# A change to a kernel

A Trainium2 kernel in raw Bass. Each change is traced through the code before it is run; then its result is given, and at the end why.

## The inputs

From the reference program:

~~~python
D_MODEL = 1024
BATCH = 1
SEQ = 512
DEPTH = 2
A_HEADS = 4
A_DK = 64
A_DV = 64
B_HEADS = 8
B_GROUPS = 2
B_HPG = B_HEADS // B_GROUPS
B_DH = 64
C_HEADS = 4
C_DH = 64
MIX_WIDTH = A_HEADS * A_DV + B_HEADS * B_DH + C_HEADS * C_DH
D_FF = 4 * D_MODEL
ROPE_THETA = 500000.0
ROT_DIM = B_DH // 4
EPS = 1e-6
NEG_BIG = -1e30
POS_BIG = 1e30
TINY = 1e-30
HGRN_CHUNK = 64
CMP_BLOCK = 32
CMP_STRIDE = 16
CMP_HIDDEN = 128
SEL_BLOCK = 64
SEL_TOPK = 16
WINDOW = 512
NSA_QBLOCK = 64
FOX_QBLOCK = 128
IN_SPLIT = (
    A_HEADS * A_DK, A_HEADS * A_DK, A_HEADS * A_DV, A_HEADS * A_DV,
    B_HEADS * B_DH,
    B_GROUPS * B_DH, B_GROUPS * B_DH,
    B_GROUPS * B_DH, B_GROUPS * B_DH,
    B_GROUPS * B_DH, B_GROUPS * B_DH,
    3 * B_HEADS,
    C_HEADS * C_DH, C_HEADS * C_DH, C_HEADS * C_DH, C_HEADS,
)
IN_WIDTH = sum(IN_SPLIT)
GRID_W = 64
Q_BLOCK = 128
A_HEAD_DIM = 64
A_ROT = A_HEAD_DIM // 4
A_Q = A_HEADS * 2 * A_HEAD_DIM
A_K = A_HEADS * 2 * A_HEAD_DIM
B_NOPE = 64
def setup_inputs(seed=0):
    out = dict(first_inputs(seed))
    for name, value in second_inputs(seed + 1).items():
        if name != "x":
            out[name + "_2"] = value
    return out
def setup_inputs(seed=0):
    import zlib
    import numpy as np
    out = dict(_drawn_inputs(seed))
    spreads = {}
    factors = {'hgrn_lb_logits': 2.873,
     'hgrn_onorm_g': 4.092,
     'nsa_qn_g': 8.0,
     'nsa_kn_g': 8.0,
     'nsa_cmp_pos': 5.445,
     'fox_qn_g': 5.579,
     'fox_kn_g': 6.067,
     'fox_fb': 27.41,
     'even_lam_q1_2': 7.242,
     'even_lam_k1_2': 8.0,
     'even_lam_q2_2': 8.0,
     'even_lam_k2_2': 6.391,
     'even_subln_g_2': 33.202,
     'even_q_norm_g_2': 8.0,
     'even_w_uq_2': 2.927,
     'even_kv_norm_g_2': 8.0,
     'odd_rel_bias_2': 43.86,
     'b_router_group_2': 6.918,
     'b_router_expert_2': 20.98}
    for name, (base, spread) in spreads.items():
        noise = np.random.default_rng([zlib.crc32(name.encode()), seed]).standard_normal(out[name].shape)
        drawn = base * np.exp(spread * noise) if base else spread * noise
        out[name] = jnp.asarray(drawn.astype(out[name].dtype))
    for name, factor in factors.items():
        out[name] = (out[name] * factor).astype(out[name].dtype)
    return out
~~~

## The kernel

This version passes the check below. Parts that the changes do not touch are left out, as marked.

~~~python
import math
from contextlib import ExitStack
import concourse.bass as bass
from concourse import mybir
F32 = mybir.dt.float32
F32R = mybir.dt.float32r
U32 = mybir.dt.uint32
ALU = mybir.AluOpType
ACT = mybir.ActivationFunctionType
AX = mybir.AxisListType
ADD, SUB, MUL, MAX, MIN = ALU.add, ALU.subtract, ALU.mult, ALU.max, ALU.min
NEG = -1e30
TINY = 1e-30
BOUND = 1e38
S, D = 512, 1024
# ... lines 16 to 78 left out
        self.h, self.step, self.n, self.at = handle, step, 0, {}
    def __call__(self, *key):
        self.n += self.step
        self.at[key] = self.n
# ... lines 83 to 101 left out
        self.S, self.real, self.e, self.seen = S, real, Null(), {}
# ... lines 103 to 105 left out
    def wait_ge(self, name, *key):
        sig = self.S[name]
        if self.counting:
            return
        value = sig.at[key]
        if self.seen.get(name, 0) < value:
            self.seen[name] = value
            self.real.wait_ge(sig.h, value)
    def wait_any(self, names, *key):
        if self.counting:
            return
        have = [n for n in names if key in self.S[n].at]
        assert have, (names, key)
        for n in have:
            self.wait_ge(n, *key)
    def then(self, name, inst, *key):
        key = key or ("step", self.S[name].n)
        inst.then_inc(*self.S[name](*key))
        self.wait_ge(name, *key)
# ... lines 125 to 131 left out
def bc(ap, axis, n):
# ... lines 133 to 135 left out
    return a.broadcast_to(sh)
# ... lines 137 to 146 left out
class Kern:
# ... lines 148 to 151 left out
        at = (nc.sbuf_base + 31) // 32 * 32
        ctx.enter_context(nc.sbuf_tensor("arena", [128, self.total], F32))
        self.mem = nc.alloc_sbuf_tensor_at("mem", [128, self.total], F32, offset=at)
        self.at, self.rounded = at, {}
# ... lines 156 to 159 left out
        self.S = Sigs(nc, ctx)
# ... lines 161 to 164 left out
    def m(self, off, n, parts=128, p0=0):
        assert off + n <= self.total, (off, n)
        return self.mem[p0:p0 + parts, off:off + n]
    def r(self, off, n):
        assert off + n <= self.total and n <= 4096, (off, n)
        if (off, n) not in self.rounded:
            self.rounded[off, n] = self.nc.alloc_sbuf_tensor_at(f"r{off}_{n}", [128, n], F32R,
# ... lines 172 to 183 left out
    def layout(self):
# ... lines 185 to 187 left out
        self.slots = [self.alloc(4096) for _ in range(3)]
# ... lines 189 to 238 left out
        self.chunks, self.where, self.before, self.freed = weight_chunks(self.A), {}, {}, {}
        held, order, at, even = {}, list(self.slots), 0, 0
# ... lines 241 to 346 left out
        self.K, self.S, self.name, self.prev = K, K.S, name, prev.name if prev else None
# ... lines 348 to 363 left out
        K = self.K
# ... lines 365 to 373 left out
        K, S = self.K, self.S
# ... lines 375 to 393 left out
    S, v = K.S, dve.e
# ... lines 395 to 408 left out
    def __init__(self, K, name, prev, lo, src=None, hi=None, first=4, ready=None):
# ... lines 410 to 412 left out
        K = self.K
# ... lines 414 to 451 left out
        self.k, self.at, self.stride = k, at, stride or n
        self.mode, self.n, self.chunk, self.hi, self.lo = mode, n, chunk, hi, lo
        self.group, self.first, self.last, self.acts, self.dves, self.gain = group, first, last, acts, dves, gain
class Dense(Stage):
    DEPTH = 4
    BANKS = ("dn_ev_a", "dn_ev_v")
    def __init__(self, K, name, prev, jobs, turn=None):
# ... lines 459 to 462 left out
        K = self.K
# ... lines 464 to 470 left out
        K = self.K
        job, kk = self.plan[i]
        o = K.spare + 1024 * ((self.p0 + i) % 4)
        n, at = job.n, job.at + kk * job.stride
# ... lines 475 to 494 left out
    def product(self, pe, i, j):
        job, kk = self.plan[i]
        _, wh, wl = self.piece(i)
# ... lines 498 to 544 left out
    def high(self, act, i):
        job, kk = self.plan[i]
        w, wh, _ = self.piece(i)
# ... lines 548 to 596 left out
        K = self.K
# ... lines 598 to 606 left out
def adds(K, n, alpha=None, factor=None):
# ... lines 608 to 620 left out
    S, e = K.S, (act or dve).e
# ... lines 622 to 687 left out
def ropes(dve, name, x, half, cs, scratch, *key):
    e, (p, t, n, _) = dve.e, x.shape
# ... lines 690 to 703 left out
class Mixer(Dense):
# ... lines 705 to 726 left out
        K, F = self.K, self.F
# ... lines 728 to 740 left out
        K, S, l = self.K, self.S, self.F.l
# ... lines 742 to 756 left out
        S = self.S
# ... lines 758 to 841 left out
        K, S, sid = self.K, self.S, self.name
# ... lines 843 to 853 left out
        K, S, sid, v = self.K, self.S, self.name, dve.e
# ... lines 855 to 865 left out
        K, S, sid = self.K, self.S, self.name
# ... lines 867 to 872 left out
        F, S = self.F, self.S
# ... lines 874 to 879 left out
        F, S, v = self.F, self.S, dve.e
# ... lines 881 to 887 left out
        F, K, v = self.F, self.K, dve.e
# ... lines 889 to 902 left out
        F, K, S, sid = self.F, self.K, self.S, self.name
# ... lines 904 to 929 left out
        F, K, S, sid, v = self.F, self.K, self.S, self.name, dve.e
# ... lines 931 to 945 left out
        F, K, S, sid = self.F, self.K, self.S, self.name
# ... lines 947 to 953 left out
        F, K, S, sid = self.F, self.K, self.S, self.name
# ... lines 955 to 968 left out
        F, S, sid, v = self.F, self.S, self.name, dve.e
# ... lines 970 to 983 left out
    def pool(self, pool):
        F, S, sid, v = self.F, self.S, self.name, pool.e
# ... lines 986 to 990 left out
        for lev in range(1, 9):
# ... lines 992 to 998 left out
            right = P2[:, :, 1, L - 1:L].broadcast_to([128, nb, L])
            left = P2[:, :, 0, L - 1:L].broadcast_to([128, nb, L])
            pool.then("hg_up", v.tensor_tensor(S2[:, :, 0, :], S2[:, :, 0, :], right, MUL))
            v.tensor_tensor(P2[:, :, 1, :], P2[:, :, 1, :], left, MUL).then_inc(*S["hg_ps"](sid, lev + 1))
    def finish_act(self, act):
# ... lines 1004 to 1006 left out
        for _ in head_norm(self.K, act, None, "ho", (self.name,), *self.result()):
            yield
    def result(self):
        K, F = self.K, self.F
        return (F.O.rearrange("p (n d) -> p n d", n=16), 16, 64, K.g[F.l]["hgrn_onorm_g"],
                self.osq.rearrange("p (n d) -> p n d", n=16), K.small[:, 32:48])
    def finish_dve(self, dve):
        K, F, S, sid, v, g = self.K, self.F, self.S, self.name, dve.e, self.G
# ... lines 1015 to 1022 left out
        for _ in norm:
# ... lines 1024 to 1034 left out
        K, F = self.K, self.F
# ... lines 1036 to 1039 left out
        S, (x, sq, ss) = self.S, self.keys()
# ... lines 1041 to 1049 left out
        K, S, l, v, (x, sq, ss) = self.K, self.S, self.F.l, dve.e, self.keys()
# ... lines 1051 to 1071 left out
    def unit(self, k, what):
        K, F = self.K, self.F
        t, c, n, gn, roped, _ = what
# ... lines 1075 to 1077 left out
    def norms(self, act, dve):
        K, units, going = self.K, self.units(), []
        eng = act or dve
        for k in range(len(units) + 1):
# ... lines 1082 to 1088 left out
            if k:
                for _ in going[k - 1]:
# ... lines 1091 to 1098 left out
        K, F, S, l = self.K, self.F, self.S, self.F.l
# ... lines 1100 to 1141 left out
        K, F, S, l = self.K, self.F, self.S, self.F.l
# ... lines 1143 to 1163 left out
        K, F, S, l, v = self.K, self.F, self.S, self.F.l, dve.e
# ... lines 1165 to 1217 left out
        S, l, v = self.S, self.F.l, dve.e
# ... lines 1219 to 1231 left out
class Causal(Stage):
    UNITS, AHEAD = 20, 5
# ... lines 1234 to 1238 left out
        self.F, self.M = F, M
        super().__init__(K, name, prev)
    def setup(self):
        K, F, W, H = self.K, self.F, self.F.W, self.K.HTo
# ... lines 1243 to 1264 left out
        self.M.osq = K.m(W, 1024)
        self.M.G = K.m(W + 1024, 1024).rearrange("p (t n) -> p t n", t=4)
        self.added = [n for n in range(self.UNITS) if not self.direct(n)]
# ... lines 1268 to 1270 left out
        for n in range(self.UNITS):
# ... lines 1272 to 1276 left out
        K.frees(("hold", F.l), "cz_b", self.name, self.UNITS - 1, 2)
    def batch(self, n):
        return (n + 2) // 4
    def closes(self, n):
        return n + 1 < self.UNITS and self.batch(n) < self.batch(n + 1)
    def ebuf(self, n):
        return n % 2 if n < 4 else 2 + n % 3
    def levels(self, n):
        return (4, 5) if n == 0 else (n + self.AHEAD,) if n + self.AHEAD < self.UNITS else ()
# ... lines 1286 to 1328 left out
    def pe_level(self, pe, n, p):
        K, S, sid = self.K, self.S, self.name
        kq, kk, q1, k1, _, _ = self.unit(n)
# ... lines 1332 to 1344 left out
    def pe_rows(self, pe, b):
        S, sid = self.S, self.name
        bank = self.claim(pe, ("m", b))
        for n in range(self.UNITS):
# ... lines 1349 to 1354 left out
    def pe_scores(self, pe, n, p):
        K, S, sid = self.K, self.S, self.name
        _, kk, q1, k1, k2, _ = self.unit(n)
        b = self.batch(n)
        pe.wait_ge("cz_row", sid, "m", b)
        pe.wait_ge("cz_dup", sid, *kk, "low", 1)
        if n:
            pe.wait_ge("cz_e", sid, n - 1, p)
        bank, row = K.bank[p], self.MR[b % 2]
        for j, c in (((0, 0),), ((1, 0), (3, 384)), ((2, 0),))[p]:
            qs, ks = slice(128 * j, 512), slice(128 * j, 128 * j + 128)
            out = bank[:, c:c + 512 - 128 * j]
            pe.e.matmul(out, k1[:, ks], q1[:, qs], start=True, stop=False)
            pe.e.matmul(out, k2[:, ks], q1[:, qs], start=False, stop=False)
            pe.e.matmul(out, self.sel[(n + 2) % 4], row[:, qs], start=False, stop=False)
            r = pe.e.matmul(bank[:, c:c + 128], self.identr, self.maskk, start=False, stop=True)
        r.then_inc(*S["cz_b"](sid, n, p))
    def pe_values(self, pe, n, t):
        S, sid = self.S, self.name
        slot, e = self.unit(n)[5], self.ebuf(n)
        if t == 0 and n >= 2:
            pe.wait_ge("cz_out", sid, n - 2)
        blocks = ((0, self.EX[e], 128 * t), (1, self.EY[e], 128 * t - 128), (2, self.EZ[e], 128 * t - 256),
                  (3, self.EY[e], 384))
        for j, src, c in blocks[0:t + 1]:
            pe.wait_ge("cz_e", sid, n, (0, 1, 2, 1)[j])
            r = pe.e.matmul(self.result(n)[:, 65 * t:65 * t + 65], src[:, c:c + 128], self.F.V[:, j, slot, :],
                            start=j == 0, stop=j == t)
        if t == 3:
            r.then_inc(*S["cz_pv"](sid, n))
# ... lines 1385 to 1387 left out
        S, sid, KC = self.S, self.name, self.F.KC
# ... lines 1389 to 1396 left out
        K, S, sid = self.K, self.S, self.name
# ... lines 1398 to 1405 left out
        S, sid = self.S, self.name
# ... lines 1407 to 1420 left out
        K, F, S, sid = self.K, self.F, self.S, self.name
# ... lines 1422 to 1428 left out
    def pe(self, pe):
        K, S, sid = self.K, self.S, self.name
# ... lines 1431 to 1441 left out
        for n in range(self.UNITS + 1):
            now, old, new = n < self.UNITS, n > 0, self.levels(n) if n < self.UNITS else ()
# ... lines 1444 to 1448 left out
            if now:
                for p in range(3):
                    self.pe_scores(pe, n, p)
            if old:
                for t in range(4):
                    self.pe_values(pe, n - 1, t)
# ... lines 1455 to 1472 left out
        sid, q = self.name, key[0] in ("q", "fq")
# ... lines 1474 to 1484 left out
    def act_exp(self, act, n):
        S, sid, e = self.S, self.name, self.ebuf(n)
        before = [m for m in range(n) if self.ebuf(m) == e]
# ... lines 1488 to 1501 left out
        F, S, sid = self.F, self.S, self.name
# ... lines 1503 to 1511 left out
    def act(self, act):
        S, sid = self.S, self.name
# ... lines 1514 to 1519 left out
        for n in range(self.UNITS):
# ... lines 1521 to 1540 left out
        sid, (his, los), ps = self.name, self.targets(key), self.ring(key)
# ... lines 1542 to 1550 left out
        S, sid, b, i = self.S, self.name, self.batch(n), (n + 2) % 4
# ... lines 1552 to 1563 left out
        F, S, sid, v = self.F, self.S, self.name, dve.e
# ... lines 1565 to 1582 left out
        K, F, S, sid, v = self.K, self.F, self.S, self.name, dve.e
# ... lines 1584 to 1617 left out
        K, F, S, sid, v = self.K, self.F, self.S, self.name, dve.e
# ... lines 1619 to 1641 left out
    def dve(self, dve):
        K, S, sid, v = self.K, self.S, self.name, dve.e
# ... lines 1644 to 1653 left out
        for n in range(self.UNITS + 1):
# ... lines 1655 to 1660 left out
            for m in self.levels(n) if n < self.UNITS else ():
# ... lines 1662 to 1666 left out
        sid, (his, los) = self.name, self.targets(key)
# ... lines 1668 to 1673 left out
        sid = self.name
# ... lines 1675 to 1695 left out
class Ffn(Dense):
    def __init__(self, K, name, prev, l, hlo, turn):
# ... lines 1698 to 1700 left out
        late = [base + 512 * i for i in range(15)] + [hlo + 6144]
        self.ah = [K.r(o, 512) for o in early[0:8] + late[0:8]]
        self.al = [K.r(o, 512) for o in early[8:16] + late[8:16]]
# ... lines 1704 to 1723 left out
        K, v = self.K, dve.e
# ... lines 1725 to 1731 left out
        S, i = self.S, 16 * job.half + 4 * job.c + j
# ... lines 1733 to 1743 left out
        S, i, v = self.S, 16 * job.half + 4 * job.c + j, dve.e
# ... lines 1745 to 1757 left out
    def __init__(self, K, l, names, off, other=None):
        self.K, self.l, self.names = K, l, (names, l)
        self.gb, self.bb = K.m(off, 1024), K.m(off + 1024 if other is None else other, 1024)
    def load(self, sp):
        for b, n in ((self.gb, "_g_2"), (self.bb, "_b_2")):
            sp.e.dma_start(b, self.K.A[self.names[0] + n][self.l].partition_broadcast(128)).then_inc(
                *self.K.S["d_ln"](self.names))
class Out(Dense):
    def __init__(self, K, name, prev, chunk, hi, lo, alpha=None, turn=None):
        lo = lo if callable(lo) else K.block(lo)
        jobs = [Job("tok", 512, (*chunk, n), K.block(hi), lo, n, **adds(K, n, alpha)) for n in range(2)]
        super().__init__(K, name, prev, jobs, turn)
class Even:
    def __init__(self, K):
        o, H = K.L0, K.HTo
        def rows(at, n, t=4):
            return K.m(o + at, n).rearrange("p (t n) -> p t n", t=t)
        self.QK, self.V = rows(0, 4096), rows(4096, 2048)
        self.LH, self.LL = (K.r(o + at, 1536).rearrange("p (k n) -> p k n", k=3) for at in (4096, 7808))
        self.LC, self.lo = rows(6144, 1664), o + 9344
        self.MIX = rows(9344, 2048)
        self.KF = K.m(o + 13440, 3072).rearrange("p (t h d) -> p t h d", t=4, h=8)
        self.UQ = K.m(o + 16512, 3072).rearrange("p (q t n) -> p q t n", q=4, t=4)
        self.VB = rows(19584, 2048)
        self.squared = [K.m(o + 13440 + 256 * i, 256) for i in range(8)]
        c = o + 21664
        self.r2, self.sg = K.m(c, 128).rearrange("p (t n) -> p t n", t=4), K.m(c + 128, 128)
        self.lam4 = K.m(c + 256, 256).rearrange("p (w n) -> p w n", w=4)
        self.qg, self.kg, self.lam = K.m(c + 512, 2), K.m(c + 520, 1), K.m(c + 528, 8)
        self.f = K.m(c + 536, 8).rearrange("p (w t) -> p w t", w=2)
        self.SUM, self.krs = K.m(c + 544, 128), K.m(c + 672, 192)
        self.c, self.r0, self.ss, self.var = (K.m(c + 864 + 16 * i, 16) for i in range(4))
        self.scratch = K.m(o + 7808, 1536)
        self.heads = [[K.m(o + 6144 + 1024 * i + 512 * w, 512) for w in range(2)] for i in range(2)]
        self.pairs = [[[K.r(o + at + 512 * w, 512)[0:96, :] for w in range(4)] for at in ats]
# ... lines 1793 to 1799 stand in the diff
        A = K.A
        self.loads = [(self.lam4[:, i, :], A[f"even_lam_{n}_2"][0].partition_broadcast(128))
                      for i, n in enumerate(("q1", "k1", "q2", "k2"))]
        self.loads += [(self.sg, A["even_subln_g_2"][0].partition_broadcast(128)), (K.m(c, 128), A["c_rope2"]),
                       (self.qg, A["even_q_norm_g_2"]), (self.kg, A["even_kv_norm_g_2"])]
    def mixed_lo(self, k):
        return self.mixed[k][1]
class EvenProj(Dense):
    def __init__(self, K, name, prev, M):
        self.M = M
        hi, lo = K.block(K.HTo), K.block(M.lo)
        def scaled(w, *pieces):
            def acts(act, st, job, j, ps):
                if j % 2 == 0:
                    for dst, view in pieces:
                        r = act.e.activation(dst(j), view(ps), ACT.Copy, scale=M.f[:, w, j:j + 1])
                    r.then_inc(*st.S["dn_ev_a"](st.name, job.group, j))
            def dves(dve, st, job, j, ps):
                if j % 2:
                    for dst, view in pieces:
                        r = dve.e.tensor_scalar(dst(j), view(ps), M.f[:, w, j:j + 1], None, MUL)
                    r.then_inc(*st.S["dn_ev_v"](st.name, job.group, j))
            return {"acts": acts, "dves": dves}
        def part(p):
            return lambda ps: ps.rearrange("p (h d) -> p h d", h=4)[:, :, 64 * p:64 * p + 64]
        def plain(c, n, g, dst):
            return Job("tok", n, ("even", c), hi, lo, g, **copies(dst))
        jobs = [plain(3, 416, 0, lambda j: M.LC[:, j, :]), plain(0, 512, 1, lambda j: M.QK[:, j, 0:512])]
        for i in range(2):
            jobs.append(Job("tok", 384, ("mla",), lambda kk: M.LH[:, kk, :], lambda kk: M.LL[:, kk, :], 2 + i, gain=M.qg,
                            k=2, at=384 * i, stride=768, **scaled(
                                0, (lambda j, i=i: M.UQ[:, 2 * i:2 * i + 2, j, :],
                                    lambda ps: ps.rearrange("p (q n) -> p q n", q=2)))))
# ... lines 1833 to 1852 left out
        K, M, S = self.K, self.M, self.S
# ... lines 1854 to 1867 left out
    def act_beside(self, act, i):
        K, M, S = self.K, self.M, self.S
# ... lines 1870 to 1885 left out
        if i == 15:
            act.wait_ge("ev_v", "dots")
            act.e.activation(M.lam[:, 0:2], M.lam[:, 0:2], ACT.Exp).then_inc(*S["ev_a"]("lam"))
# ... lines 1889 to 1894 left out
    def dve_beside(self, dve, i):
        K, M, S, v = self.K, self.M, self.S, dve.e
        lam, lam_init = M.lam, 0.8 - 0.6 * math.exp(-0.3 * 0)
# ... lines 1898 to 1903 left out
        if i == 12:
# ... lines 1905 to 1911 left out
            v.tensor_reduce(lam[:, 0:2], pv[:, :, 0, :], AX.X, ADD).then_inc(*S["ev_v"]("dots"))
# ... lines 1913 to 1915 left out
        if i == 16:
            dve.wait_ge("ev_a", "lam")
            dve.then("ev_v", v.tensor_tensor(lam[:, 2:3], lam[:, 1:2], lam[:, 0:1], SUB))
            dve.then("ev_v", v.tensor_scalar(lam[:, 2:3], lam[:, 2:3], -lam_init, None, ADD))
# ... lines 1920 to 1925 left out
            for g in (2, 3):
                self.out(dve, g)
            for p in range(4):
                x = M.UQ[:, p].rearrange("p t (h d) -> p t h d", h=2)[:, :, :, 64:96]
                ropes(dve, "ev_v", x, 16, M.r2, M.scratch[:, 384 * p:384 * p + 384], "uq", p)
        if i == 25:
            self.out(dve, 1)
            ropes(dve, "ev_v", M.QK[:, :, 0:512].rearrange("p t (n d) -> p t n d", n=8), 8, K.rope, M.scratch, "q")
        if i == 30:
            self.out(dve, 6)
            ropes(dve, "ev_v", M.QK[:, :, 512:1024].rearrange("p t (n d) -> p t n d", n=8), 8, K.rope, M.scratch[:, 768:],
                  "k")
        if i == 33:
            dve.wait_ge("ev_k", "rope")
            dve.wait_ge("em_t", "even_mix", "k", 0)
            v.tensor_copy(M.heads[0][1], K.bank[0][:, :]).then_inc(*S["em_lo"]("even_mix", "k", 0))
    def pool(self, pool):
        M = self.M
        pool.wait_end(self.entered)
        pool.wait_ge("ev_v", "kr", "roped")
        pool.e.tensor_copy(M.KF[:, :, :, 64:96], bc(M.LC[:, :, 384:416], 2, 8)).then_inc(*self.S["ev_k"]("rope"))
class EvenMix(Stage):
    UNITS = 32
    def __init__(self, K, name, prev, M):
        self.M = M
        super().__init__(K, name, prev)
    def setup(self):
        self.due, self.claims = {}, []
        for h in (1, 2, 3):
            for i, what in enumerate("kq"):
                self.due[4 * h - 3 + i] = (what, h)
        for h in range(8):
# ... lines 1958 to 1972 stand in the diff
            return M.T[n % 4], n - 4
# ... lines 1974 to 1980 stand in the diff
        return tuple((self.K.bank[3 + m], (n - 1, m) if n > 16 else (14 + m, 0)) for m in range(2))
    def out(self, g):
        return self.K.bank[5 + g % 2]
    def sums(self, s):
        return self.M.SUM[:, s:s + 1]
    def negm(self, s):
        return self.M.SUM[:, 64 + s:65 + s]
    def pair(self, h):
        return self.M.pairs[h // 2 % 2][h % 2]
    def lately(self, eng, what, h):
        last = {"k": 2 * 4 * (h - 1) - 1, "q": 2 * 4 * (h - 1) - 1}.get(what)
        if what in ("mk", "mq"):
            last = {0: None, 1: 31, 2: 39, 3: 47}[h // 2]
        if last is not None and last > 0:
            eng.wait_ge("at_qk", self.name, last)
    def freed(self, eng, key):
        eng.wait_ge("em_hi" if key[0] == "q" else "em_lo", self.name, *key)
    def pe_turn(self, pe, key):
        K, M, S, (what, h) = self.K, self.M, self.S, key
        i = self.claims.index(key)
        if i:
            self.freed(pe, self.claims[i - 1])
        if what == "x":
            pe.wait_ge("em_v", self.name, "mixed", h)
        for t in range(4):
            if what in "kq":
                c = 128 * h + (512 if what == "k" else 0)
                src = M.QK[:, t, c:c + 128]
            elif what == "x":
                src = M.MIX[:, t, 128 * h:128 * h + 128]
            elif what == "mk":
                src = M.KF[:, t, h, :]
            else:
                src = M.UQ[:, h // 2, t, 96 * (h % 2):96 * (h % 2) + 96]
            n = 96 if what[0] == "m" else 128
            r = pe.e.transpose(K.bank[7][0:n, 128 * t:128 * t + 128], src, K.ident)
        r.then_inc(*S["em_t"](self.name, what, h))
    def pe_scores(self, pe, n):
        K, M, S, sid, (g, t) = self.K, self.M, self.S, self.name, divmod(n, 4)
        qs = slice(128 * t, 128 * t + 128)
        for m in range(2):
            if n < 16:
                pe.wait_ge("em_hi", sid, "q", g)
                pe.wait_ge("em_lo", sid, "k", g)
            else:
                for what in ("mk", "mq"):
                    pe.wait_ge("em_lo", sid, what, 2 * (g - 4) + m)
            s = 2 * n + m
            if s >= 3:
                pe.wait_ge("at_exp", sid, s - 3)
            bank = K.bank[s % 3][:, :]
            if n < 16:
                q, k = M.heads[g % 2]
                rows = slice(64 * m, 64 * m + 64)
                r = pe.e.matmul(bank, q[rows, qs], k[rows, :], start=True, stop=True)
            else:
                qh, ql, kh, kl = self.pair(2 * (g - 4) + m)
                r = mm(pe.e, bank, [(qh[:, qs], kh), (qh[:, qs], kl), (ql[:, qs], kh)])
            r.then_inc(*S["at_qk"](sid, s))
    def pe_weights(self, pe, n):
# ... lines 2041 to 2047 stand in the diff
                pe.wait_any(("at_ev_a", "at_ev_v"), sid, *before)
            for i in range(4):
                c = slice(128 * i, 128 * i + 128)
                r = pe.e.transpose(bank[:, c], self.ebuf(n, m)[0][:, c], K.ident)
            r.then_inc(*S["at_turn"](sid, n, m))
    def pe_values(self, pe, n):
        K, M, S, sid, (g, t) = self.K, self.M, self.S, self.name, divmod(n, 4)
        if t == 0 and g >= 2:
            if g < 6:
                pe.wait_ge("em_hi", sid, "raw", g - 2)
            else:
                pe.wait_ge("em_lo", sid, "x", g - 2)
        for m in self.maps(n):
            pe.wait_any(("at_ev_a", "at_ev_v"), sid, n, m)
        o, c = self.out(g), slice(128 * t, 128 * t + 128)
        for j in range(4):
            ks = slice(128 * j, 128 * j + 128)
            if n < 16:
                r = pe.e.matmul(o[:, c], self.tbuf(n, 0)[0][:, ks], M.V[:, j, 128 * g:128 * g + 128], start=j == 0,
                                stop=j == 3)
            else:
                for m in range(2):
                    h = 2 * (g - 4) + m
                    r = pe.e.matmul(o[64 * m:64 * m + 64, c], M.VB[:, j, 64 * h:64 * h + 64],
                                    self.tbuf(n, m)[0][:, ks], start=j == 0, stop=j == 3, skip_group_check=True)
# ... lines 2073 to 2087 stand in the diff
            return
        self.lately(act, what, h)
        act.wait_ge("em_t", sid, what, h)
        ps, scale = K.bank[7], {"q": 0.125, "mq": 96.0 ** -0.5}.get(what, 1.0)
        if what == "q":
            dst = M.heads[h % 2][0]
        elif what == "x":
            dst = M.mixed[h][0]
        else:
            dst, ps = self.pair(h)[0 if what == "mq" else 2], ps[0:96]
        act.e.activation(dst, ps[:, :], ACT.Copy, scale=scale).then_inc(*S["em_hi"](sid, what, h))
# ... lines 2099 to 2107 stand in the diff
                if before is not None and before >= 0:
# ... lines 2109 to 2122 stand in the diff
                if g < 4:
                    act.e.activation(M.MIX[:, :, 128 * g:128 * g + 128],
                                     self.out(g)[:, :].rearrange("p (t d) -> p t d", t=4),
# ... lines 2126 to 2132 stand in the diff
                self.follow.begin_act(act, 3)
    def dve_turned(self, dve, key):
        K, M, S, sid, v, (what, h) = self.K, self.M, self.S, self.name, dve.e, key
        ps = K.bank[7]
        if what == "q":
            return
        self.lately(dve, what, h)
        if what == "k":
            dve.wait_ge("em_t", sid, what, h)
            r = v.tensor_copy(M.heads[h % 2][1], ps[:, :])
        else:
            dve.wait_ge("em_hi", sid, what, h)
            if what == "x":
                r = v.tensor_tensor(M.mixed[h][1], ps[:, :], M.mixed[h][0].bitcast(F32), SUB)
            elif what == "mk":
                _, _, hi, lo = self.pair(h)
                r = v.tensor_tensor(lo, ps[0:96, :], hi.bitcast(F32), SUB)
            else:
                hi, lo, _, _ = self.pair(h)
                r = v.scalar_tensor_tensor(lo, ps[0:96, :], 96.0 ** -0.5, hi.bitcast(F32), MUL, SUB)
        r.then_inc(*S["em_lo"](sid, what, h))
    def dve_maximum(self, dve, s):
        dve.wait_ge("at_qk", self.name, s)
        dve.e.tensor_reduce(self.negm(s), self.K.bank[s % 3][:, :], AX.X, MAX,
                            negate=True).then_inc(*self.S["at_max"](self.name, s))
    def dve_sums(self, dve, n):
        M, S, sid, v = self.M, self.S, self.name, dve.e
        dve.wait_ge("at_exp", sid, 2 * n + 1)
# ... lines 2161 to 2188 stand in the diff
                r.then_inc(*S["em_v"](sid, "mixed", h))
# ... lines 2190 to 2212 stand in the diff
                v.tensor_tensor(M.mixed[g][1], self.out(g)[:, :], M.mixed[g][0].bitcast(F32),
                                SUB).then_inc(*S["em_lo"](sid, "x", g))
            self.dve_norm(dve, n)
            if n == 33:
                self.follow.begin_dve(dve, 3)
    def pool(self, pool):
# ... lines 2219 to 2234 stand in the diff
        pool.wait_ge("em_hi", sid, "raw", h)
        pool.e.tensor_tensor(M.sq[h].rearrange("p (t d) -> p t d", t=4), x, x, MUL).then_inc(*S["em_q"](sid, h))
# ... lines 2237 to 2244 stand in the diff
        super().__init__(K, name, prev, lo, src=src, ready=ready)
    def parts(self, u):
        t = u // 2
        if self.into:
            yield (lambda hs: hs[u % 2].rearrange("p k (c r) -> p k r c", r=8)[:, :, 2 * t:2 * t + 2, :],
                   self.ps(u).rearrange("p k (r c) -> p k r c", r=2))
            return
        turned = self.ps(u).rearrange("p k (c r) -> p k r c", r=8)
        for c0, first, n in ((16 * t + 8, 0, 16),) if t < 3 else ((56, 0, 8), (0, 8, 8)):
            yield (lambda hs, c0=c0, n=n: hs[u % 2].rearrange("p k (r c) -> p k r c", r=8)[:, :, :, c0:c0 + n],
                   turned[:, :, :, first:first + n])
    def act_unit(self, act, u):
        act.wait_ge("nx_turn", self.name, u)
        for place, ps in self.parts(u):
            r = act.e.activation(place(self.hr), ps, ACT.Copy)
        r.then_inc(*self.S["nx_hi"](self.name, u))
    def dve_unit(self, dve, u):
        dve.wait_ge("nx_hi", self.name, u)
        for place, ps in self.parts(u):
            r = dve.e.tensor_tensor(place(self.lr), ps, place(self.hr).bitcast(F32), SUB)
        r.then_inc(*self.S["nx_lo"](self.name, u))
class Odd(Stage):
    UNITS = 32
    @staticmethod
    def memory(K):
        o = K.L0
        return (K.m(o, 8192).rearrange("p (t n) -> p t n", t=4),
                K.m(o + 8192, 4160).rearrange("p (t h d) -> p t h d", t=4, h=16))
    @staticmethod
    def jobs(K, lo):
        S, (QK, V) = K.S, Odd.memory(K)
        def shifted(c):
            def acts(act, st, job, j, ps):
# ... lines 2278 to 2293 left out
    def setup(self):
        K = self.K
        o, self.QK, self.V = K.L0 + 12352, *self.memory(K)
        self.tiles = []
        for at in (o, o + 3072, K.HTo):
# ... lines 2299 to 2305 left out
        self.due = {}
        for k in range(2, 16):
            self.due.setdefault(max(0, 2 * k - 5), []).append(k)
# ... lines 2309 to 2321 left out
        K, S, sid, (hp, keys) = self.K, self.S, self.name, (k // 2, k % 2 == 0)
# ... lines 2323 to 2328 left out
    def pe_scores(self, pe, n):
        K, S, sid, (h, half) = self.K, self.S, self.name, divmod(n, 2)
        q, k1, k2 = self.tiles[h // 2 % 3][h % 2]
        pe.wait_ge("cz_lo", sid, h // 2 * 2 + 1)
        pe.wait_ge("cz_dup", sid, h // 2, h % 2)
        if n >= 3:
            pe.wait_ge("at_max", sid, n - 3)
        for u in (2 * half, 2 * half + 1):
            o = K.bank[n % 3][:, 256 * (u % 2):256 * (u % 2) + 256]
            qs = q[:, 128 * u:128 * u + 128]
            for c, k0, w in ((0, 128 * u, 256),) if u < 3 else ((0, 384, 128), (128, 0, 128)):
                for i, k in enumerate((k1, k2)):
                    r = pe.e.matmul(o[:, c:c + w], qs, k[:, k0:k0 + w], start=i == 0, stop=i == 1)
        r.then_inc(*S["at_qk"](sid, n))
    def pe_weights(self, pe, n):
        K, S, sid = self.K, self.S, self.name
        pe.wait_ge("at_exp", sid, n)
        if n >= 2:
            pe.wait_any(("at_ev_a", "at_ev_v"), sid, n - 2)
        for i in range(4):
            c = slice(128 * i, 128 * i + 128)
            r = pe.e.transpose(K.bank[3 + n % 2][:, c], self.Eb[n % 3][:, c], K.ident)
        r.then_inc(*S["at_turn"](sid, n))
    def pe_values(self, pe, n):
        K, S, sid, (h, half) = self.K, self.S, self.name, divmod(n, 2)
        pe.wait_any(("at_ev_a", "at_ev_v"), sid, n)
        if n == 0:
            pe.wait_ge("od_one", sid)
        if half == 0 and h >= 2:
            pe.wait_ge("at_fin", sid, h - 2)
        for u in (2 * half, 2 * half + 1):
            for i in range(2):
                w = self.Tb[n % 3][:, 256 * (u % 2) + 128 * i:256 * (u % 2) + 128 * i + 128]
                r = pe.e.matmul(self.out(h)[:, 65 * u:65 * u + 65], w, self.V[:, (u + i) % 4, h, :], start=i == 0,
                                stop=i == 1)
        r.then_inc(*S["at_pv"](sid, n))
    def out(self, h):
        return self.K.bank[5 + h % 2]
    def pe(self, pe):
# ... lines 2368 to 2370 left out
        for n in range(self.UNITS + 4):
            for k in self.due.get(n, ()):
                self.pe_turn(pe, k)
            if n < self.UNITS:
                self.pe_scores(pe, n)
            if 0 <= n - 2 < self.UNITS:
                self.pe_weights(pe, n - 2)
            if n >= 4:
                self.pe_values(pe, n - 4)
    def act_high(self, act, k):
        S, sid, (hp, keys) = self.S, self.name, (k // 2, k % 2 == 0)
# ... lines 2382 to 2388 left out
    def act(self, act):
        S, sid = self.S, self.name
# ... lines 2391 to 2393 left out
        for ph, n in lagged(self.UNITS, 0, 2):
            if ph == 0:
                for k in self.due.get(n, ()):
# ... lines 2397 to 2411 left out
        S, sid, (hp, keys) = self.S, self.name, (k // 2, k % 2 == 0)
# ... lines 2413 to 2419 left out
    def dve(self, dve):
        K, S, sid, v = self.K, self.S, self.name, dve.e
# ... lines 2422 to 2424 left out
        for ph, n in lagged(self.UNITS, 0, 2, 5):
            h, half = divmod(n, 2)
            if ph == 0:
# ... lines 2428 to 2437 left out
                for k in self.due.get(n, ()):
# ... lines 2439 to 2452 left out
    def pool(self, pool):
        S, sid = self.S, self.name
        pool.wait_end(self.prev)
        pool.then("od_one", pool.e.memset(self.V[:, :, :, 64], 1.0), sid)
        for hp in range(8):
# ... lines 2458 to 2460 left out
            for i in range(2):
                rows, other = slice(64 * i, 64 * i + 64), slice(64 - 64 * i, 128 - 64 * i)
                _, k1, k2 = self.tiles[hp % 3][i]
                pool.then("cz_dup", pool.e.tensor_copy(k1[other, :], k2[rows, :].bitcast(F32)))
                pool.then("cz_dup", pool.e.tensor_copy(k2[other, :], k1[rows, :].bitcast(F32)), sid, hp, i)
class OutRoute(Out):
    def __init__(self, K, name, prev, l, chunk, lo, source=None):
        self.l, self.source = l, source
        self.gains = Gains(K, l, "ln1", K.o1 + 6144)
        super().__init__(K, name, prev, chunk, K.HTo, lo, alpha=ALPHA)
    def setup(self):
        super().setup()
        K, o, o1 = self.K, self.K.L0, self.K.o1
# ... lines 2474 to 2504 left out
        K, S, l, A = self.K, self.S, self.l, self.K.A
# ... lines 2506 to 2559 left out
        S = self.S
# ... lines 2561 to 2574 left out
        K, S, l = self.K, self.S, self.l
# ... lines 2576 to 2582 left out
    def act_turned(self, act, t):
        K, S, l = self.K, self.S, self.l
        if t >= 2:
            act.wait_ge("rt_p", l, "logits", t - 2)
        for half in range(2):
            act.wait_ge("rt_p", l, "turn", t, half)
            act.e.activation(self.XT[t % 2][:, 4 * half:4 * half + 4, :], self.turned(t, half),
                             ACT.Copy).then_inc(*S["rt_x"](l, t, half))
# ... lines 2591 to 2600 left out
    def act(self, act):
        S, l = self.S, self.l
        super().act(act)
        self.act_root(act, 0)
        self.act_turned(act, 0)
        for t in range(1, 4):
            self.act_root(act, t)
            self.act_turned(act, t)
# ... lines 2609 to 2616 left out
        K, S, l, v = self.K, self.S, self.l, dve.e
# ... lines 2618 to 2638 left out
        K, S, sid, v = self.K, self.S, self.name, dve.e
# ... lines 2640 to 2683 left out
        K, S, l, v = self.K, self.S, self.l, dve.e
# ... lines 2685 to 2723 left out
        K, S, l, v, oh = self.K, self.S, self.l, dve.e, self.oh
# ... lines 2725 to 2755 left out
        K, S, l, sid = self.K, self.S, self.l, self.name
# ... lines 2757 to 2771 left out
class Experts(Stage):
# ... lines 2773 to 2777 left out
    def setup(self):
        K, o1, l = self.K, self.K.o1, self.l
# ... lines 2780 to 2795 left out
        self.place = {(e, i): n for n, (_, e, i) in enumerate(self.turns)}
# ... lines 2797 to 2817 left out
        K, name = self.K, ("moe", self.l, e, i // 4)
# ... lines 2819 to 2823 left out
        S, l = self.S, self.l
# ... lines 2825 to 2831 left out
    def pe_up(self, pe, e):
        K, S, l = self.K, self.S, self.l
        for i in range(8):
# ... lines 2835 to 2841 left out
            _, wh, wl = self.piece(e, i)
# ... lines 2843 to 2847 left out
    def pe_down(self, pe, e):
        K, S, l = self.K, self.S, self.l
# ... lines 2850 to 2852 left out
        for i in range(8, 12):
            pe.wait_ge("ex_wl", l, e, i)
            _, wh, wl = self.piece(e, i)
# ... lines 2856 to 2881 left out
    def act_high(self, act, n):
        _, e, i = self.turns[n]
# ... lines 2884 to 2886 left out
        w, wh, _ = self.piece(e, i)
        act.e.activation(wh, w, ACT.Copy).then_inc(*self.S["ex_wh"](self.l, e, i))
    def act_turned(self, act, e):
        for half in range(2):
            act.wait_ge("ex_turn", self.l, e, half)
            act.e.activation(self.XH[e % 2][:, 4 * half:4 * half + 4, :], self.turned(half),
                             ACT.Copy).then_inc(*self.S["ex_xh"](self.l, e, half))
# ... lines 2894 to 2910 left out
    def act(self, act):
# ... lines 2912 to 2914 left out
        self.act_turned(act, 0)
        for n, (c, _, i) in enumerate(self.turns):
# ... lines 2917 to 2921 left out
            if i == 0 and c:
                self.act_turned(act, c)
# ... lines 2924 to 2930 left out
    def dve_low(self, dve, n):
        _, e, i = self.turns[n]
# ... lines 2933 to 2950 left out
    def dve(self, dve):
# ... lines 2952 to 2955 left out
        for n, (c, _, i) in enumerate(self.turns):
# ... lines 2957 to 3248 left out
~~~

## The check

Each version is built for the chip and then run in the instruction-level simulator with its race detector on. The run must end, and the outputs must be finite and agree with the reference within bounds. A version can fail by a data race, a semaphore race, a deadlock, NaN or inf, wrong values, a read of memory that it has not written, or a refusal by the build. The simulator fills memory that was never written with NaN and refuses most reads of bytes that still belong to an earlier tile.

## Change 1, to the kernel above

~~~diff
--- before.py
+++ after.py
@@ -1793,7 +1793,8 @@
                       for ats in ((0, 2048), (11392, 6144))]
         self.E = [K.m(at, 512) for at in [K.spare + 512 * i for i in range(4)] + [o + 8192, o + 8704]]
         self.T = [K.m(K.spare + 2048 + 512 * i, 512) for i in range(4)]
-        self.late = [K.m(o + 512 * i, 512) for i in range(8)]
+        self.late_t = [K.m(o + 512 * i, 512) for i in range(4)]
+        self.late_e = [K.m(o + at + 512 * i, 512) for at, n in ((13440, 6), (2048, 2)) for i in range(n)]
         self.sq = [K.m(H + 512 * i, 512) for i in range(4)]
         self.mixed = [(K.block(H)(k), K.r(o + (22760 + 512 * k if k < 4 else 13440 + 768 * k), 512))
                       for k in range(8)]
@@ -1958,15 +1959,17 @@
             for i, what in enumerate(("mk", "mq")):
                 self.due[11 + 2 * h + i] = (what, h)
         for h in range(4):
-            self.due[27 + h] = ("x", h)
+            self.due[28 + h] = ("x", h)
         self.claims = [self.due[n] for n in sorted(self.due)]
+    def on_dve(self, n):
+        return n % 2 == 0
     def maps(self, n):
         return (0,) if n < 16 else (0, 1)
     def ebuf(self, n, m):
         M = self.M
         if n < 28:
             return M.E[n % 3 * 2 + m], n - 3
-        return M.late[n % 2 * 2 + m], n - 2 if n >= 30 else None
+        return M.late_e[2 * (n - 28) + m], None
     def tbuf(self, n, m):
         M = self.M
         if n < 16:
@@ -1974,7 +1977,7 @@
         i = n % 2 * 2 + m
         if n < 28:
             return M.T[i], n - 2 if n >= 18 else 12 + i
-        return M.late[4 + i], n - 2 if n >= 30 else None
+        return M.late_t[i], n - 2 if n >= 30 else None
     def turned(self, n):
         if n < 16:
             return ((self.K.bank[3 + n % 2], (n - 2, 0)),)
@@ -2041,7 +2044,7 @@
         K, S, sid = self.K, self.S, self.name
         for m, (bank, before) in zip(self.maps(n), self.turned(n)):
             if n < 16:
-                pe.wait_ge("em_c", sid, n)
+                pe.wait_any(("em_c", "em_g"), sid, n)
             else:
                 pe.wait_ge("em_n", sid, n, m)
             if before[0] >= 0:
@@ -2073,15 +2076,15 @@
         r.then_inc(*S["at_pv"](sid, n))
     def pe(self, pe):
         pe.wait_end(self.prev)
-        for n in range(self.UNITS + 4):
+        for n in range(self.UNITS + 5):
+            if n < self.UNITS:
+                self.pe_scores(pe, n)
             if n in self.due:
                 self.pe_turn(pe, self.due[n])
-            if n < self.UNITS:
-                self.pe_scores(pe, n)
-            if 0 <= n - 2 < self.UNITS:
-                self.pe_weights(pe, n - 2)
-            if n >= 4:
-                self.pe_values(pe, n - 4)
+            if 0 <= n - 3 < self.UNITS:
+                self.pe_weights(pe, n - 3)
+            if n >= 5:
+                self.pe_values(pe, n - 5)
     def act_turned(self, act, key):
         K, M, S, sid, (what, h) = self.K, self.M, self.S, self.name, key
         if what == "k":
@@ -2099,9 +2102,7 @@
     def act(self, act):
         K, M, S, sid = self.K, self.M, self.S, self.name
         act.wait_end(self.prev)
-        for n in range(self.UNITS + 5):
-            if n in self.due:
-                self.act_turned(act, self.due[n])
+        for n in range(self.UNITS + 6):
             for m in range(2) if n < self.UNITS else ():
                 s, (e, before) = 2 * n + m, self.ebuf(n, m)
                 act.wait_ge("at_max", sid, s)
@@ -2109,14 +2110,16 @@
                     act.wait_ge("at_turn", sid, before, self.maps(before)[-1])
                 act.e.activation(e, K.bank[s % 3][:, :], ACT.Exp, bias=self.negm(s),
                                  accum_out=self.sums(s)).then_inc(*S["at_exp"](sid, s))
-            u = n - 2
+            if n in self.due:
+                self.act_turned(act, self.due[n])
+            u = n - 3
             if 0 <= u < self.UNITS:
                 dst, before = self.tbuf(u, 0)
                 act.wait_ge("at_turn", sid, u, 0)
                 if before is not None and before >= 0:
                     act.wait_ge("at_pv", sid, before)
                 act.e.activation(dst, self.turned(u)[0][0][:, :], ACT.Copy).then_inc(*S["at_ev_a"](sid, u, 0))
-            u = n - 5
+            u = n - 6
             if u >= 0 and u % 4 == 3:
                 g = u // 4
                 act.wait_ge("at_pv", sid, u)
@@ -2126,7 +2129,7 @@
                                      ACT.Copy).then_inc(*S["em_hi"](sid, "raw", g))
                 else:
                     act.e.activation(M.mixed[g][0], self.out(g)[:, :], ACT.Copy).then_inc(*S["em_hi"](sid, "x", g))
-            if n == 24:
+            if n == 25:
                 act.wait_ge("em_v", sid, "var")
                 act.e.activation(M.var, M.var, ACT.Sqrt).then_inc(*S["em_a"](sid, "root"))
             if n == 33:
@@ -2161,28 +2164,32 @@
         if n < 16:
             c = M.c[:, n:n + 1]
             dve.then("em_v", v.reciprocal(c, self.sums(2 * n + 1)))
-            v.tensor_scalar(c, c, self.sums(2 * n), M.lam[:, 2:3], MUL, MUL).then_inc(*S["em_r"](sid, n))
+            r = v.tensor_scalar(c, c, self.sums(2 * n), M.lam[:, 2:3], MUL, MUL)
+            if self.on_dve(n):
+                dve.then("em_v", r)
+            else:
+                r.then_inc(*S["em_r"](sid, n))
         else:
             r = M.SUM[:, 2 * n:2 * n + 2]
             v.reciprocal(r, r).then_inc(*S["em_r"](sid, n))
     def dve_norm(self, dve, n):
         M, S, sid, v = self.M, self.S, self.name, dve.e
-        if 10 <= n <= 22 and n % 4 == 2:
+        if 11 <= n <= 23 and n % 4 == 3:
             h = n // 4 - 2
             dve.wait_ge("em_q", sid, h)
             dve.then("em_v", v.tensor_reduce(M.ss[:, 4 * h:4 * h + 4], M.sq[h].rearrange("p (t d) -> p t d", t=4), AX.X, ADD))
-        if n == 23:
+        if n == 24:
             s0 = M.SUM[:, 0:32].rearrange("p (n m) -> p n m", m=2)[:, :, 0]
             dve.then("em_v", v.reciprocal(M.r0, s0))
             dve.then("em_v", v.tensor_tensor(M.var, M.r0, M.r0, MUL))
             dve.then("em_v", v.tensor_tensor(M.var, M.var, M.ss, MUL))
             v.tensor_scalar(M.var, M.var, 1.0 / 128, 1e-6, MUL, ADD).then_inc(*S["em_v"](sid, "var"))
-        if n == 25:
+        if n == 26:
             dve.wait_ge("em_a", sid, "root")
             dve.then("em_v", v.reciprocal(M.var, M.var))
             dve.then("em_v", v.tensor_tensor(M.var, M.var, M.r0, MUL))
-        if n in (25, 26):
-            for h in (2 * n - 50, 2 * n - 49):
+        if n in (26, 27):
+            for h in (2 * n - 52, 2 * n - 51):
                 for t in range(4):
                     x = M.MIX[:, t, 128 * h:128 * h + 128]
                     r = v.scalar_tensor_tensor(x, x, M.var[:, 4 * h + t:4 * h + t + 1], M.sg, MUL, MUL)
@@ -2190,23 +2197,26 @@
     def dve(self, dve):
         K, M, S, sid, v = self.K, self.M, self.S, self.name, dve.e
         dve.wait_end(self.prev)
-        for n in range(self.UNITS + 5):
+        for n in range(self.UNITS + 6):
             if n < self.UNITS:
                 self.dve_maximum(dve, 2 * n)
             if 1 <= n <= self.UNITS:
                 self.dve_sums(dve, n - 1)
             if n < self.UNITS:
                 self.dve_maximum(dve, 2 * n + 1)
+            if 1 <= n <= 16 and self.on_dve(n - 1):
+                (e0, _), (e1, _) = self.ebuf(n - 1, 0), self.ebuf(n - 1, 1)
+                v.scalar_tensor_tensor(e0, e1, M.c[:, n - 1:n], e0, MUL, ADD).then_inc(*S["em_c"](sid, n - 1))
             if n in self.due:
                 self.dve_turned(dve, self.due[n])
-            u = n - 2
+            u = n - 3
             if 16 <= u < self.UNITS:
                 dst, before = self.tbuf(u, 1)
                 dve.wait_ge("at_turn", sid, u, 1)
                 if before is not None:
                     dve.wait_ge("at_pv", sid, before)
                 v.tensor_copy(dst, self.turned(u)[1][0][:, :]).then_inc(*S["at_ev_v"](sid, u, 1))
-            u = n - 5
+            u = n - 6
             if u >= 16 and u % 4 == 3:
                 g = u // 4
                 dve.wait_ge("em_hi", sid, "x", g)
@@ -2219,16 +2229,20 @@
         M, S, sid = self.M, self.S, self.name
         pool.wait_end(self.prev)
         for n in range(16):
-            if n >= 8 and n % 4 == 0:
+            if n in (9, 13):
                 self.pool_square(pool, n // 4 - 2)
-            pool.wait_ge("em_r", sid, n)
-            (e0, _), (e1, _) = self.ebuf(n, 0), self.ebuf(n, 1)
-            pool.then("em_n", pool.e.tensor_scalar(e1, e1, M.c[:, n:n + 1], None, MUL), sid, n)
-            pool.e.tensor_tensor(e0, e0, e1, ADD).then_inc(*S["em_c"](sid, n))
+            if not self.on_dve(n):
+                self.pool_combine(pool, n)
         for n in range(16, self.UNITS):
-            if n in (16, 19):
+            if n in (17, 20):
                 self.pool_square(pool, n // 3 - 3)
             self.pool_divide(pool, n)
+    def pool_combine(self, pool, n):
+        M, S, sid = self.M, self.S, self.name
+        pool.wait_ge("em_r", sid, n)
+        (e0, _), (e1, _) = self.ebuf(n, 0), self.ebuf(n, 1)
+        pool.then("em_n", pool.e.tensor_tensor(e1, e1, M.c[:, n:n + 1].broadcast_to([128, 512]), MUL), sid, n)
+        pool.e.tensor_tensor(e0, e0, e1, ADD).then_inc(*S["em_g"](sid, n))
     def pool_square(self, pool, h):
         M, S, sid = self.M, self.S, self.name
         x = M.MIX[:, :, 128 * h:128 * h + 128]
@@ -2237,8 +2251,8 @@
     def pool_divide(self, pool, n):
         pool.wait_ge("em_r", self.name, n)
         for m in range(2):
-            e = self.ebuf(n, m)[0]
-            pool.e.tensor_scalar(e, e, self.sums(2 * n + m), None, MUL).then_inc(*self.S["em_n"](self.name, n, m))
+            e, r = self.ebuf(n, m)[0], self.sums(2 * n + m).broadcast_to([128, 512])
+            pool.e.tensor_tensor(e, e, r, MUL).then_inc(*self.S["em_n"](self.name, n, m))
 class ColumnTurn(Turn):
     def __init__(self, K, name, prev, lo, src, into, ready=None):
         self.into = into
~~~

### Trace

1. The diff, in order.
- `late` splits into `late_t` (o..o+2048) and `late_e` (six at o+13440..16512, two at o+2048..3072).
- "x" turns move from 27+h to 28+h; `on_dve` is added; `ebuf` for n>=28 has no predecessor; `tbuf` uses `late_t`.
- `pe_weights` waits on em_c or em_g.
- PE: scores go before the turn, weights lag 3, values lag 5.
- ACT: turned copies follow the exps, eviction lags 3, output lags 6, root moves to 25.
- DVE: even n<16 combine on DVE; norms run one later; lags are 3 and 6.
- Pool: squares at 9, 13, 17, 20; odd combines and divides use `tensor_tensor` with a broadcast column.

2. New E storage. Units 28, 29 and 30 take 13440..16512, exactly `M.KF` (3072 columns). Does anything still read KF? Its reader is the "mk" turn, due at 11+2h, so h=7 is at PE iteration 25. Exp 28 waits `at_max` 56, which waits `at_qk` 56, incremented by scores 28. The Trainium skill's TensorE page has matmuls completing in program order, so turn 25 has finished reading. Neighbours: `pairs[1]` ends at 11392+2048=13440, and `mixed[4][1]` starts at 13440+3072=16512. Neither overlaps.

3. Unit 31 takes o+2048..3072, which is qh and ql of `pairs[0][1]`, head 5. Scores for heads 4 and 5 are n=24..27. Exp 31 waits on `at_max` 62, hence scores 31, so those reads are over. Each late_e entry serves once (2*(n-28)+m is 0..7), so `None` is sound.

4. `late_t` is 0..2048, `pairs[0][0]`, head 4. Unit 28 writes entries 0 and 1 after `at_turn` 28 at PE iteration 31, past scores 27. Unit 29 uses entries 2 and 3. Unit 30 reuses 0 and 1 after `at_pv` 28; unit 31 waits on 29. These are ordered.

5. Older E and T buffers. Exp n waits `at_turn(n-3)`: exp 5 needs weights 2, at PE iteration 5 after scores 5. Scores 5 (s=10, 11) need `at_exp` 7 and 8, both before exp 5's m=1. Weights 2 need the combine of 2, done in DVE iteration 3, which needs `at_exp` 5. No cycle. Middle: PE iteration 20 has scores 20 and weights 17. Weights 17 wait `at_ev` of 16, done in ACT and DVE iteration 19, which needs `at_turn` 16 (PE iteration 19) and `at_pv` 12 and 13 (PE 17 and 18). Last: PE iteration 36 runs values 31; eviction 31 is in iteration 34.

6. Loop ends. PE runs 37 trips, 36-5=31. ACT and DVE run 38, 37-6=31, which handles g=7. Nothing is dropped.

7. Output banks 5 and 6. Raw g is read at ACT iteration 4g+9: 9, 13, 17, 21. Values for g+2 begin at PE iteration 4g+13 and wait on it. For x, g=4 is read at iteration 25 and values 24 start at PE 29 with the `em_lo` x 4 wait. Bank 7 stays guarded by `freed` on the previous claim.

8. Turn against scores. "mk" 4 at 19 has `lately` = `at_qk` 39, score 2*19+1, now issued before the turn. QK is last read by turn 10, and "mk" 0 is at 11, after it. Head 1's "q" comes at 2 and is needed by scores 4. ACT placing the copy after exps 2 needs only scores 2. This cannot cycle.

9. DVE combine. `dve_sums(n-1)` waits `at_exp` 2n-1, so e0 and e1 exist. The reciprocal of c is waited on, and for even n the second op is `dve.then("em_v", r)`, so c has landed before `scalar_tensor_tensor(e0, e1, c, e0, MUL, ADD)`. The value is e1*c+e0, as on Pool. Both SBUF inputs start at partition 0, so the Trainium skill's VectorE hang condition over different quadrants is not met. Trip n=16 gives on_dve(15), false; n=15 handles 14. Every unit 0..15 is combined exactly once.

10. Signals. em_c is now incremented only by DVE, em_g only by Pool; `wait_any` picks whichever has the key, even to em_c and odd to em_g. Skipped even em_r keys have no waiter: Pool waits only for odd n and n>=16. The table creating em_g is left out, so its existence cannot be checked here.

11. Pool operands. `M.c[:, n:n+1].broadcast_to([128, 512])` and the sums broadcast are fp32 SBUF views, the form the printed `pool` method uses with `P2[...]`. The e1 product is waited on before the sum. For n>=16 the reciprocal in SUM is in place before `em_r`, so multiplying is the right operation.

12. Squares and norms. Square indices: 9//4-2=0, 13//4-2=1, 17//3-3=2, 20//3-3=3. Is square 3 before divide 20 a cycle? It needs raw 3 at ACT iteration 21, which needs `at_turn` 18, `at_pv` 16 and 15. Divide 20 is needed only at PE iteration 23. No cycle. DVE sums at 11, 15, 19, 23 give h=0..3. Variance is at 24, root at ACT 25, scaling at 26 and 27 with 2n-52 = 0 and 2. "x" turns at 28..31 wait `mixed` h.

13. `follow.begin_act` at 33 stayed while lags grew. `Dense` pieces lie at K.spare..+4096, over E[0..3] and T. Could unit 27's T still be read by values 27 at PE iteration 32? In iteration 33 eviction u=30 comes first: `tbuf(30, ·)` has before=28, so ACT and DVE both wait `at_pv` 28. Values 27 and weights 27 precede it on PE. The regions are free.

14. Weighing. The riskiest new access is the unchanged follow start over T, closed by `return M.late_t[i], n - 2 if n >= 30 else None` waiting on `at_pv` 28; next is exp 28 over KF, closed by `at_max` 56. What remains is the unseen signal table and any unseen loader into L0+13440. The printed lines point to a pass.

Verdict before the run: it passes the check (chance of passing: 85 in 100).

### Result

The version passed the check. It also gave the right result on a Trainium2 chip.

## Why change 1 passed

A near version deadlocked:

~~~text
DeadlockException: Deadlock detected!
simulate(): machine quiescent with 37 timeline(s) still parked — deadlock:
  core 0 I-15292: parked on SemWait { wait: SyncWait { sync_type: semaphore, id: 192, ant_name: Some("em_r"), wait_mode: sem_ge_imm, wait_value: Some(2), wait_reg: None }, receive_overhead_ns: 35 }
  core 0 I-15409: parked on SemWait { wait: SyncWait { sync_type: semaphore, id: 194, ant_name: Some("em_c"), wait_mode: sem_ge_imm, wait_value: Some(9), wait_reg: None }, receive_overhead_ns: 29 }
[cut]
~~~

From that version to this one:

~~~diff
--- before.py
+++ after.py
@@ -2045,5 +2045,5 @@
         for m, (bank, before) in zip(self.maps(n), self.turned(n)):
             if n < 16:
-                pe.wait_ge("em_c", sid, n)
+                pe.wait_any(("em_c", "em_g"), sid, n)
             else:
                 pe.wait_ge("em_n", sid, n, m)
@@ -2243,5 +2243,5 @@
         (e0, _), (e1, _) = self.ebuf(n, 0), self.ebuf(n, 1)
         pool.then("em_n", pool.e.tensor_tensor(e1, e1, M.c[:, n:n + 1].broadcast_to([128, 512]), MUL), sid, n)
-        pool.e.tensor_tensor(e0, e0, e1, ADD).then_inc(*S["em_c"](sid, n))
+        pool.e.tensor_tensor(e0, e0, e1, ADD).then_inc(*S["em_g"](sid, n))
     def pool_square(self, pool, h):
         M, S, sid = self.M, self.S, self.name
~~~

The risk lies in `Sig`: `self.n += self.step` and `self.at[key] = self.n` give each signal one running count, and `wait_ge` waits on that count. This is sound only if the increments counted up to a waited value arrive before those counted after it.

Units 0 to 15 now split between two engines. DVE combines even units on em_c and Pool odd units on em_g; PE uses `pe.wait_any(("em_c", "em_g"), sid, n)`. Each signal has one producer in increasing unit order.

The near version put both on em_c. Its message shows waits for em_c 9 and em_r 2. Below 16 only odd units increment em_r, so 2 is unit 3, which Pool awaits. The message does not name the unit behind em_c 9; likely Pool's eight keys were counted first, making DVE's unit 0 the ninth. PE then parks at weights 0 in iteration 3, when em_c can reach only 3 (units 0, 1, 2). Exp 3 needs `at_turn` 0, DVE needs `at_exp` 7 for sums 3, and em_r 2 never comes. Counting DVE first would put 9 on unit 1, leaving `at_turn` 0 free and em_r 2 reachable.

The rule comes from the code. The counting order is left out.

The trace in hindsight. The forecast was right. Step 10 held the deciding fact, "em_c is now incremented only by DVE, em_g only by Pool", but did not say that a shared em_c would give PE a count out of arrival order. Steps 5 and 12 recount correctly: exp 5 waits on turn 2, and square 3 needs raw 3 at ACT iteration 21 while divide 20 is first needed at PE iteration 23.

Step 10 left the creation of em_g open, and step 14 an unseen loader; the pass settles that em_g exists and that no such fault shows in the check. Step 13 rests partly on left-out `begin_act` and `begin_dve` lines. Step 11 leaned on the form of `P2[...]`; the build and the chip run settle the Pool operands.

To carry over. When work signalled by one running count is divided between two engines, check that the increments counted up to each waited value arrive before those counted after it, as with a single producer per semaphore here, and that the consumer waits on the semaphore holding its key.
